# A change to a kernel

A Trainium2 kernel in raw Bass. Each change is traced through the code before it is run; then its result is given, and at the end why.

## The inputs

From the reference program:

~~~python
D_MODEL = 2048
BATCH = 1
SEQ = 256
DEPTH = 1
CTX_LEN = 256
GRID_W = 64
ATTN_HEADS = 8
ATTN_HEAD_DIM = 64
ATTN_VALUE_DIM = 2 * ATTN_HEAD_DIM
ATTN_WIDTH = ATTN_HEADS * ATTN_VALUE_DIM
QK_WIDTH = 2 * ATTN_HEADS * ATTN_HEAD_DIM
ROPE_THETA = 10000.0
Q_BLOCK = 128
POOL_WINDOWS = (2, 4, 8, 16)
POOL_GROUPS = len(POOL_WINDOWS)
POOL_WIDTH = D_MODEL // 2
POOL_GROUP_DIM = POOL_WIDTH // POOL_GROUPS
N_BRANCHES = 2
D_FF = 4 * D_MODEL
EPS = 1e-6
Q_OFF = 0
K_OFF = Q_OFF + QK_WIDTH
V_OFF = K_OFF + QK_WIDTH
P_OFF = V_OFF + ATTN_WIDTH
G_OFF = P_OFF + POOL_WIDTH
IN_WIDTH = G_OFF + N_BRANCHES * D_MODEL
DEPTH_2 = 2
N_MIXERS = 3
HEAD_DIM = 64
ROPE_DIM = HEAD_DIM // 4
ROPE_THETA_2 = 500000.0
NORM_EPS = 1e-5
A_HEADS = D_MODEL // HEAD_DIM
A_KV_HEADS = A_HEADS // 8
A_GROUP = A_HEADS // A_KV_HEADS
A_WIDTH = A_HEADS * HEAD_DIM
A_KV_WIDTH = A_KV_HEADS * HEAD_DIM
A_IN = 2 * A_WIDTH + 2 * A_KV_WIDTH
A_WINDOW = 128
A_QBLOCK = 128
B_HEADS = D_MODEL // HEAD_DIM
def setup_inputs(seed=0):
    out = dict(first_inputs(seed))
    for name, value in second_inputs(seed + 1).items():
        if name != "x":
            out[name + "_2"] = value
    return out
def setup_inputs(seed=0):
    import zlib
    import numpy as np
    out = dict(_drawn_inputs(seed))
    spreads = {}
    factors = {'q_norm_w': 4.414,
     'k_norm_w': 3.638,
     'lambda_q1': 8.0,
     'lambda_q2': 3.935,
     'norm_w_2': 8.0,
     'final_norm_w_2': 2.784,
     'a_sinks_2': 8.0,
     'b_cmp_k_pos_2': 8.0,
     'b_cmp_k_w1_2': 3.632,
     'b_cmp_k_w2_2': 3.637,
     'b_cmp_v_pos_2': 6.603}
    for name, (base, spread) in spreads.items():
        noise = np.random.default_rng([zlib.crc32(name.encode()), seed]).standard_normal(out[name].shape)
        drawn = base * np.exp(spread * noise) if base else spread * noise
        out[name] = __import__('jax').numpy.asarray(drawn.astype(out[name].dtype))
    for name, factor in factors.items():
        out[name] = (out[name] * factor).astype(out[name].dtype)
    return out
~~~

## The kernel

This version passes the check below. Parts that the changes do not touch are left out, as marked.

~~~python
from contextlib import ExitStack
import concourse.bass as bass
import concourse.mybir as mybir
import numpy as np
F32, F32R, I32 = mybir.dt.float32, mybir.dt.float32r, mybir.dt.int32
ACT = mybir.ActivationFunctionType
ALU = mybir.AluOpType
AX = mybir.AxisListType
P = 128
D = 2048
KT = D // P
NW = 512
UK = 4
L = 256
T = L // P
HEADS1, VD = 8, 128
W1 = 1024
EPS1, EPS2 = 1e-6, 1e-5
LAM_INIT = 0.8 - 0.6
HD = 64
KVG = 4
HG = 8
NC = 15
# ... lines 24 to 30 stand in the diff
UNITS = _g = 0
# ... lines 32 to 48 stand in the diff
          ("a", 8), ("b", 8)]
BUILD = {}
_b = 0
# ... lines 52 to 58 stand in the diff
OUT_ORDER = [(0, 0), (0, 1), (0, 2), (1, 0), (1, 1), (1, 2), (0, 3), (1, 3)] + [(n, k) for n in (2, 3) for k in range(4)]
OUT_DONE = {6: 0, 7: 1, 11: 2, 15: 3}
NEXT_ROWS = {9: (0, 1), 10: (2, 3), 13: (4, 5)}
FLAT = {n: i for i, n in enumerate(("a_k", "a_q0", "a_q1", "a_q2", "a_q3", "b_kc", "b_vc", "b_q0", "b_q1", "b_ks", "b_kw",
                                    "b_q2", "b_q3"))}
SMALL = 19
V_NORM1, V_NORM2, V_NORM_A, V_NORM_B, V_POOL, V_SUBLN, V_KPOS, V_VPOS, V_END = 0, 16, 32, 48, 64, 72, 73, 89, 105
# ... lines 66 to 70 left out
def dit_kernel(nc, a, out):
    ctx = ExitStack()
    sb = lambda n, s, d=F32: ctx.enter_context(nc.sbuf_tensor(n, s, d))
    sem = lambda n: ctx.enter_context(nc.semaphore(n))
    v3 = lambda ap, n: ap.rearrange("p (t n) -> p t n", n=n)
    raw = sb("raw", [P, 4, UK, NW])
    whi = sb("whi", [P, 2, UK, NW], F32R)
    wlo = sb("wlo", [P, 2, UK, NW], F32R)
    xhi = sb("xhi", [P, KT, L], F32R)
    xlo = sb("xlo", [P, KT, L], F32R)
    with nc.sbuf_tensor("hhi", [P, 8, L], F32R) as hhi, nc.sbuf_tensor("hlo", [P, 8, L], F32R) as hlo:
        pass
    qkv = sb("qkv", [P, 10240])
    with nc.sbuf_tensor("front", [P, 8192], F32), nc.sbuf_tensor("ghi", [P, KT, L], F32R) as ghi, \
            nc.sbuf_tensor("glo", [P, KT, L], F32R) as glo:
        pass
    with nc.sbuf_tensor("front2", [P, 12288], F32), nc.sbuf_tensor("chi", [P, 4, L], F32R) as chi, \
            nc.sbuf_tensor("clo", [P, 4, L], F32R) as clo:
        pass
    arena = sb("arena", [P, 16384])
    res, rows, big = arena[:, 0:4096], arena[:, 4096:8192], arena[:, 8192:16384]
    res3, rows3 = v3(res, D), v3(rows, D)
    ident = sb("ident", [P, P])
    cols1 = sb("cols1", [P, P])
    cols2 = sb("cols2", [P, V_END])
    modcol = sb("modcol", [P, 64])
    scale_x, shift_x = sb("scale_x", [P, KT]), sb("shift_x", [P, KT])
# ... lines 98 to 101 left out
    mean, rstd, neghalf = sb("mean", [P, 12]), sb("rstd", [P, 12]), sb("neghalf", [P, 12])
    lam = sb("lam", [P, 8])
# ... lines 104 to 115 left out
    scale_ctx, shift_ctx = big[:, 3648:3664], big[:, 3664:3680]
    junk = big[:, 4096:6144]
# ... lines 118 to 124 left out
    cflat = sb("cflat", [P, 2 * KT + 30])
# ... lines 126 to 186 left out
    acc = ctx.enter_context(nc.psum_tensor("acc", [P, 4, NW], F32))
    turn = ctx.enter_context(nc.psum_tensor("turn", [P, 2, NW], F32))
    aux = ctx.enter_context(nc.psum_tensor("aux", [P, 2, NW], F32))
    aux_flat = aux[:, :, :].rearrange("p b n -> p (b n)")
    turn_flat = turn[:, :, :].rearrange("p b n -> p (b n)")
    raw_in = [sem(f"raw_in{i}") for i in range(4)]
    hi_ready, lo_ready = sem("hi_ready"), sem("lo_ready")
    units_used, cond_used, shared_done = sem("units_used"), sem("cond_used"), sem("shared_done")
    acc_freed = sem("acc_freed")
    turned = sem("turned")
    hi_rounded, xt_ready = sem("hi_rounded"), sem("xt_ready")
    act_chain, dve_chain = sem("act_chain"), sem("dve_chain")
    params_in, setup_turned, cols_ready = sem("params_in"), sem("setup_turned"), sem("cols_ready")
    silu_exp, modw_ready = sem("silu_exp"), sem("modw_ready")
# ... lines 201 to 207 stand in the diff
    slab_ready, slab_turned, slabT_ready = sem("slab_ready"), sem("slab_turned"), sem("slabT_ready")
    scores1, max1, exp1, attn1 = sem("scores1"), sem("max1"), sem("exp1"), sem("attn1")
    attn_turned, attnT_ready, head_out, head_done = sem("attn_turned"), sem("attnT_ready"), sem("head_out"), sem("head_done")
    head_sq = sem("head_sq")
    y_done, y_ready, head_turned, headT_ready, up_hi, up_ready = (sem(n) for n in (
        "y_done", "y_ready", "head_turned", "headT_ready", "up_hi", "up_ready"))
    x_in, squared, res_done, norm_ready = (sem(n) for n in ("x_in", "squared", "res_done", "norm_ready"))
    zeroed, q_roped, sinks_set = sem("zeroed"), sem("q_roped"), sem("sinks_set")
    gT_ready, gates_turned = sem("gT_ready"), sem("gates_turned")
    weighted, final_act, final_dve = sem("weighted"), sem("final_act"), sem("final_dve")
    masks_in, roped, dup_ready, norm_set = (sem(n) for n in ("masks_in", "roped", "dup_ready", "norm_set"))
    flat_turned, flat_copied, norm_turned, norm_copied = (sem(n) for n in (
        "flat_turned", "flat_copied", "norm_turned", "norm_copied"))
    scored, topped, sink_set, exped, weighed, summed, round_summed, taken, gate_tanh, o_ready, o_hi = (sem(n) for n in (
        "scored", "topped", "sink_set", "exped", "weighed", "summed", "round_summed", "taken", "gate_tanh", "o_ready", "o_hi"))
    probs_turned = sem("probs_turned0"), sem("probs_turned1")
    probsT_ready = sem("probsT_act"), sem("probsT_dve")
    cmp_scored, cmp_topped, cmp_exped, cmp_weighed, cmp_pT_ready, v_wide_ready = (sem(n) for n in (
        "cmp_scored", "cmp_topped", "cmp_exped", "cmp_weighed", "cmp_pT_ready", "v_wide_ready"))
    cmp_w_in, blk_ready, hid_ready = (sem(n) for n in ("cmp_w_in", "blk_ready", "hid_ready"))
# ... lines 228 to 245 stand in the diff
            count[0] += 1
            ins.then_inc(signal, 1)
            eng.wait_ge(signal, plus(count[0], count[1], i))
        def looped(per, turns):
# ... lines 250 to 253 left out
                count[0], count[1] = start + per * turns, 0
            return end
        return link, looped
    block = ctx.enter_context(nc.Block())
# ... lines 258 to 264 stand in the diff
            if n >= 4:
                before = LOADS[0:n - 3]
                if before[-1] == "plain":
# ... lines 268 to 291 stand in the diff
                    load_unit(w[k * 512:(k + 1) * 512, c0 + j * NW:c0 + (j + 1) * NW])
        def output_blocks(w):
            for n, k in OUT_ORDER:
# ... lines 295 to 301 stand in the diff
        for h in range(HEADS1):
            for k in range(4):
                load_unit(a["w_in"][k * 512:(k + 1) * 512, 2 * D + h * NW:2 * D + (h + 1) * NW])
        for j in range(4):
            for k in range(4):
                up = (a["w_b_up"], a["w_a_up"])[k // 2]
                load_unit(up[(k % 2) * 512:(k % 2 + 1) * 512, j * NW:(j + 1) * NW])
# ... lines 309 to 328 left out
        for half in range(2):
            for t, through in enumerate((final_act, final_dve)):
                cols = slice(half * W1, (half + 1) * W1)
                sp.wait_ge(through, half + 1)
                sp.dma_start(out[t * P:(t + 1) * P, cols], rows3[:, t, cols]).then_inc(out_sent, 16)
        sp.wait_ge(out_sent, 64)
    @block.gpsimd
# ... lines 336 to 342 stand in the diff
            (vec2[V_NORM2:V_NORM_A, :], a["norm_mlp_w"].rearrange("(r n) -> r n", n=P)),
            (vec2[V_NORM_A:V_POOL, :], a["norm_w"].rearrange("l (r n) -> (l r) n", n=P)),
            (vec2[V_POOL:V_SUBLN, :], a["pool_scale"].rearrange("(r n) -> r n", n=P)),
            (vec2[V_SUBLN:V_KPOS, :], a["subln_w"].rearrange("(r n) -> r n", n=P)),
            (vec2[V_KPOS:V_VPOS, :], a["kpos"].rearrange("(l two) d -> l (two d)", two=2)),
            (vec2[V_VPOS:V_END, :], a["vpos"].rearrange("(l two) d -> l (two d)", two=2)),
            (qkw[:, 0, :], a["q_norm_w"].partition_broadcast(P)), (qkw[:, 1, :], a["k_norm_w"].partition_broadcast(P)),
            (rcos, a["c_cos"]), (rsin, a["c_sin"]), (invf[:, 0, :], a["c_invf"]),
            (pos2[:, :], a["positions"].rearrange("(t p) -> p t", p=P)),
            (sinks[:, :], a["sinks"].partition_broadcast(P)),
        ] + [(lamv[:, n, :], a[f"lam{n}"].partition_broadcast(P)) for n in range(4)]
        assert len(small) == SMALL
# ... lines 355 to 360 stand in the diff
            pool.tensor_tensor(rstd_o, mean_o, neghalf[:, 0:1], ALU.pow).then_inc(rstd_ready, 1)
# ... lines 362 to 368 stand in the diff
        pool.dma_start(poolw, a["pool_w"].rearrange("g (c p) n -> p g c n", p=P)).then_inc(pool_in, 16)
        root(RMS["att1"], 12)
        with pool.Fori(0, HEADS1 - 1) as h:
            root(RMS["att1"] + 1, 12, h, 3)
            root_of_output(RMS["att1"] + 2, h)
            root_of_output(RMS["att1"] + 3, h)
        root_of_output(RMS["att1"] + 22)
        root_of_output(RMS["att1"] + 23)
        pool.wait_ge(modcol_taken, 1 + CONDITIONS1 + 8)
        pool.dma_start(ga_b, a["b_mod"][2 * D:3 * D].partition_broadcast(P)).then_inc(bias_in, 16)
        pool.dma_start(gm_b, a["b_mod"][5 * D:6 * D].partition_broadcast(P)).then_inc(bias_in, 16)
        pool.dma_start(tab[:, 0:672], a["c_masks"]).then_inc(masks_in, 16)
        pool.wait_ge(acc_freed, GROUP["wo"])
        pool.dma_start(res3, a["x"].rearrange("(t p) n -> p t n", p=P)).then_inc(x_in, 16)
        root(RMS["mlp"], 2)
        pool.wait_ge(xt_ready, BUILD["hidden"])
        pool.memset(yacc, 0.0).then_inc(zeroed, 1)
        root(RMS["a"], 2)
        at = ATTN["a"]
        pool.wait_ge(sinks_set, 1)
        for q in range(ROUNDS * at["slots"]):
# ... lines 390 to 394 left out
            to = at["prob"][q % 2].rearrange("p (c u n) -> p c u n", c=2, u=2)[:, :, :, keys]
# ... lines 396 to 413 left out
    def _(act):
        for signal in (head_sq, exp1):
            act.sem_inc(signal, 1)
        link, looped = chained(act, act_chain)
        def split_halves(first, n, i=None, per=0, loads=0):
            loads = loads or per
            for k, half in ((h // 2, h % 2) for h in range(first, first + n)):
                if k < UNITS:
                    n = LOAD_OF_UNIT[k]
                    if half == 0:
                        act.wait_ge(raw_in[n % 4], plus(16 * (n // 4 + 1), 4 * loads, i))
                    if k >= 2:
                        act.wait_ge(units_used, plus(2 * k - 3 + half, 2 * per, i))
                    on = slice(half * UK // 2, (half + 1) * UK // 2)
                    act.activation(whi[:, k % 2, on], raw[:, n % 4, on], ACT.Copy).then_inc(hi_ready, 1)
        def split(u, n, i=None, per=0, loads=0):
            split_halves(2 * u, 2 * n, i, per, loads)
        def group_done(last, i=None, per=0):
# ... lines 432 to 434 left out
        def build(g, k, dst, scale=None, shift=None, i=None, per=0):
            bank = turn[:, g % 2, :]
# ... lines 437 to 444 left out
            else:
                if g % 8 >= 2:
                    act.wait_ge(xt_ready, g - 1)
# ... lines 448 to 452 left out
        act.dma_start(ident[:, :], a["c_ident"]).then_inc(c_in, 16)
        act.dma_start(vec1[96:112, :], a["c"].rearrange("(r n) -> r n", n=P)).then_inc(c_in, 16)
        act.dma_start(vec1[112:128, :], a["c_ctx"].rearrange("(r n) -> r n", n=P)).then_inc(c_in, 16)
        act.dma_start(vec1[0:96, :], a["b_mod"].rearrange("(r n) -> r n", n=P)).then_inc(c_in, 16)
        act.wait_ge(setup_turned, 1)
# ... lines 458 to 484 stand in the diff
            act.activation(dst.rearrange("p k n -> p (k n)"), mtmp[:, n % 2, :], ACT.Copy).then_inc(hi_rounded, 1)
        def take_product(p):
            front_done(act, p)
            act.activation(front_destination(p), banks(p), ACT.Copy).then_inc(acc_freed, 1)
# ... lines 489 to 508 stand in the diff
                    if b in (2, 4):
                        copy_front_condition(2 * (quarter + 1) + (b == 4))
# ... lines 511 to 517 stand in the diff
                    act.activation(rops[:, :, :], ang, ACT.Sin)
                    act.activation(ropc[:, :, :], angk, ACT.Sin).then_inc(sin_done, 1)
                if quarter == 3 and b in (3, 4):
                    for n in range(2 * (b - 3), 2 * (b - 3) + 2):
# ... lines 522 to 531 left out
        def copy_head(h):
            act.wait_ge(head_turned, h + 1)
            act.activation(heads[:, h, :], aux[:, 1, 256:512], ACT.Copy, scale=cols2[:, V_SUBLN:V_SUBLN + 1]).then_inc(headT_ready, 1)
        def round_up(g):
            src = dT[:, 2 * g:2 * g + 2, :] if g < 4 else heads[:, 2 * g - 8:2 * g - 6, :]
# ... lines 537 to 611 left out
        def quarter(e, u0, b0, last=False):
# ... lines 613 to 671 left out
        def attention(name):
# ... lines 673 to 676 left out
            def exponentials(q):
# ... lines 678 to 682 left out
                for c in range(2):
                    for u in range(2):
# ... lines 685 to 687 left out
                        ins = act.activation(x, x, ACT.Exp, scale=-1.0, bias=m8[:, q % 2, k:k + 1],
                                             accum_out=s8[:, q % 2, k:k + 1])
# ... lines 690 to 747 left out
        def step(kind, n):
# ... lines 749 to 757 left out
            elif kind == "turn_hidden":
# ... lines 759 to 761 left out
                else:
                    for k in range(2):
                        src = aux[:, 1, k * 60:(k + 1) * 60].rearrange("p (g n) -> p g n", g=KVG)
# ... lines 765 to 794 left out
        for half in range(2):
            part = rows3[:, 0, half * W1:(half + 1) * W1]
            act.activation(part, part, ACT.Copy, scale=rstd[:, 0:1]).then_inc(final_act, 1)
    @block.vector
    def _(dve):
        dve.sem_inc(modcol_taken, 1)
        link, looped = chained(dve, dve_chain)
        bc = lambda ap, shape: ap.to_broadcast(shape)
        def split_halves(first, n, i=None, per=0):
            for k, half in ((h // 2, h % 2) for h in range(first, first + n)):
                if k < UNITS:
                    on = slice(half * UK // 2, (half + 1) * UK // 2)
                    dve.wait_ge(hi_ready, plus(2 * k + 1 + half, 2 * per, i))
                    dve.tensor_tensor(wlo[:, k % 2, on], raw[:, LOAD_OF_UNIT[k] % 4, on], whi[:, k % 2, on].bitcast(F32), ALU.subtract)\
                       .then_inc(lo_ready, 1)
        def split(u, n, i=None, per=0):
            split_halves(2 * u, 2 * n, i, per)
        def group_done(last, i=None, per=0):
# ... lines 813 to 815 left out
        def build(g, k, hi, lo, scale=None, shift=False, i=None, per=0):
            dve.wait_ge(hi_rounded, plus(g + 1, per, i))
            bank = turn[:, g % 2, :]
            flat = lambda x: x[:, k:k + 2, :].rearrange("p k n -> p (k n)")
            if shift:
                dve.tensor_tensor(flat(lo), mtmp[:, g % 2, :], flat(hi).bitcast(F32), ALU.subtract).then_inc(xt_ready, 1)
            elif scale is None:
                dve.tensor_tensor(flat(lo), bank, flat(hi).bitcast(F32), ALU.subtract).then_inc(xt_ready, 1)
            else:
# ... lines 825 to 827 left out
                ins.then_inc(xt_ready, 1)
        def left_operand_of_conditions():
            sc = silu_c[:, :, :].rearrange("p c k -> p k c")
            dve.memset(cflat[:, 2 * KT:], 0.0).then_inc(modw_ready, 1)
            dve.tensor_copy(cvec, sc).then_inc(modw_ready, 1)
        def mean_of_blocks(sums, eps):
            dve.wait_ge(sumsq_ready, sums)
            link(dve.tensor_reduce(mean[:, 0:T], sq_part, AX.X, ALU.add))
# ... lines 836 to 872 stand in the diff
            dve.wait_ge(params_in, 16 * SMALL)
            for n in range(2):
                ins = dve.tensor_tensor_reduce(out=big[:, 3680:3744], in0=lamv[:, 2 * n, :], in1=lamv[:, 2 * n + 1, :], scale=1.0,
                                               scalar=0.0, op0=ALU.mult, op1=ALU.add, accum_out=lam[:, n:n + 1])
                link(ins) if n == 0 else ins.then_inc(lam_sum, 1)
            for n in range(2):
                w = qkw[:, n, :].rearrange("p (f two d) -> p f two d", f=2, two=2)
# ... lines 880 to 900 left out
        def mean_squares(h, i):
            src = qk6[:, :, bass.ds(h * P, P)]
            link(dve.tensor_tensor(slab, src, src, ALU.mult), i)
            link(dve.tensor_reduce(mean[:, 0:12], slab.rearrange("p s (c d) -> p (s c) d", c=2), AX.X, ALU.add), i)
            dve.tensor_scalar(mean[:, 0:12], mean[:, 0:12], 1.0 / HD, EPS1, ALU.mult, ALU.add).then_inc(mean_ready, 1)
        def prepare(h, i, root):
            src = qk6[:, :, bass.ds(h * P, P)]
            dve.wait_ge(rstd_ready, root)
            link(dve.tensor_tensor(pairs_of(slab), pairs_of(src),
                                   bc(rstd[:, 0:12].rearrange("p (s c) -> p s c", c=2).unsqueeze(3), [P, 6, 2, HD]), ALU.mult), i)
            sw = sinw.rearrange("p s (f two d) -> p s f two d", f=2, two=2)
            for c in range(2):
                for two in range(2):
                    ins = dve.tensor_tensor(halves(slab2)[:, :, c, :, two, :], halves(slab)[:, :, c, :, 1 - two, :],
                                            sw[:, :, :, two, :], ALU.mult)
            link(ins, i)
# ... lines 917 to 935 stand in the diff
                    if b in (3, 5):
                        take_front_condition(2 * (quarter + 1) + (b == 5))
# ... lines 938 to 951 stand in the diff
        u0 = UNIT["att"]
        def low_up(g):
            dve.wait_ge(up_hi, g + 1)
            src = dT[:, 2 * g:2 * g + 2, :] if g < 4 else heads[:, 2 * g - 8:2 * g - 6, :]
            dve.tensor_tensor(xlo[:, 2 * g:2 * g + 2, :], src, xhi[:, 2 * g:2 * g + 2, :].bitcast(F32), ALU.subtract).then_inc(up_ready, 1)
        def head(h, i, last=False):
            def probabilities(t):
                dve.wait_ge(scores1, plus(t + 1, T, h))
                link(dve.tensor_reduce(lam[:, 0:2], turn[:, :, :], AX.X, ALU.max), i)
                dve.tensor_scalar(lam[:, 0:2], lam[:, 0:2], -(HD ** -0.5), None, ALU.mult).then_inc(max1, 1)
# ... lines 962 to 966 left out
            def output(t):
                root = RMS["att1"] + (2 if last else 3) + t
# ... lines 969 to 1010 left out
        def add_condition(b):
            dve.wait_ge(modcol_ready, 1 + CONDITIONS1 + 8 + b + 1)
            part = (ga_b, gm_b)[b // 4][:, (b % 4) * NW:(b % 4 + 1) * NW]
# ... lines 1014 to 1054 left out
        def quarter(e, u0, g0, b0, s0, last=False):
            def square(n):
                dve.wait_ge(acc_freed, plus(g0 + n + 1, 6, e))
                part = hid[:, :, n * NW:(n + 1) * NW]
# ... lines 1059 to 1071 left out
            for n in range(4):
# ... lines 1073 to 1079 left out
                part = yacc[:, :, cols]
# ... lines 1081 to 1114 left out
        def twice(src):
            src = src.rearrange("p t (g d) -> p t g d", g=KVG)
# ... lines 1117 to 1133 left out
        def attention(name):
# ... lines 1135 to 1142 left out
                dve.tensor_tensor(v3(at["half"][g], L), acc[:, 2:4, :].rearrange("p b (c n) -> p (b c) n", c=2),
                                  bc(at["norm"].unsqueeze(1), [P, 4, L]), ALU.mult).then_inc(acc_freed, 1)
# ... lines 1145 to 1196 left out
            def compressed_maxima(n):
                t = n % T
                sc = heads_cmp(cmp_p[n % 2])
# ... lines 1200 to 1207 left out
            def compressed_weights(n):
                g, t = divmod(n, T)
                sc = heads_cmp(cmp_p[n % 2])
# ... lines 1211 to 1246 left out
        def add_output(name, n):
            part = res3[:, :, n * NW:(n + 1) * NW]
# ... lines 1249 to 1322 left out
        for half in range(2):
            part = rows3[:, 1, half * W1:(half + 1) * W1]
            dve.tensor_scalar(part, part, rstd[:, 1:2], None, ALU.mult).then_inc(final_dve, 1)
    @block.tensor
    def _(pe):
        for signal, n in ((modcol_ready, 1), (slab_turned, 1)):
            pe.sem_inc(signal, n)
        def multiply(u, k, k_units, bank0, k_first=0, hi=xhi, lo=xlo, i=None, per=0, tiles=range(UK), used=True):
            for kk in tiles:
                if kk % 2 == 0:
                    pe.wait_ge(lo_ready, plus(2 * u + 1 + kk // 2, 2 * per, i))
                kt = k_first + UK * k + kk
                w_hi, w_lo = whi[:, u % 2, kk], wlo[:, u % 2, kk]
                for t in range(T):
                    bank = acc[:, bank0 + t, :]
                    tok = slice(t * P, (t + 1) * P)
                    pe.matmul(bank, hi[:, kt, tok], w_hi, start=kt == k_first, stop=False, skip_group_check=True)
                    pe.matmul(bank, hi[:, kt, tok], w_lo, start=False, stop=False, skip_group_check=True)
                    mm = pe.matmul(bank, lo[:, kt, tok], w_hi, start=False, stop=kt == k_first + UK * k_units - 1,
                                   skip_group_check=True)
                if kk % 2 == 1 and used:
                    mm.then_inc(units_used, 1)
            return mm
        def product(u0, g, k_units, k_first=0, hi=xhi, lo=xlo, built=None, i=None, per=0, g_count=0, g_per=0):
# ... lines 1347 to 1352 left out
        def condition(c, k, bank, i=None, per=0, loads=0):
            n = LOAD_OF_COND[c]
            pe.wait_ge(raw_in[n % 4], plus(16 * (n // 4 + 1), 4 * loads, i))
            for kk in range(UK):
                kt = UK * k + kk
                mm = pe.matmul(bank[32 * kk:32 * (kk + 1), :], cflat[:, 2 * kt:2 * kt + 32], raw[:, n % 4, kk],
                               start=k == 0, stop=k == 3, tile_position=(0, 32 * kk))
            mm.then_inc(cond_used, 1)
# ... lines 1361 to 1367 stand in the diff
            for s in range(4):
# ... lines 1369 to 1380 stand in the diff
            for g in pairs:
                n = (BUILD[name] if name in BUILD else name) + g
                if ready is not None:
                    ready(g)
                if n >= 2:
                    pe.wait_ge(xt_ready, plus(n - 1, per, i))
# ... lines 1387 to 1391 left out
        def built(name, i=None, per=0):
            return lambda k: pe.wait_ge(xt_ready, plus(BUILD[name] + 2 * k + 2, per, i))
        def first_group(name, build, src, hi=xhi, lo=xlo, ready=None):
# ... lines 1395 to 1412 left out
        pe.wait_ge(c_in, 64)
        pe.transpose(aux[:, 0, 0:P], vec1, ident[:, :]).then_inc(setup_turned, 1)
        pe.wait_ge(modw_ready, 2)
        for c in range(4):
            front_condition(c)
# ... lines 1418 to 1440 stand in the diff
            if quarter < 3:
# ... lines 1442 to 1456 stand in the diff
                    else:
                        pe.wait_ge(xt_ready, BUILD["mix"])
                    for c in range(2):
                        s = 2 * n + c
# ... lines 1461 to 1579 left out
        def quarter(e, u0, g0, b0, s0, first=False, last=False):
# ... lines 1581 to 1655 left out
        def multiply_out(name, i, tiles=range(UK)):
# ... lines 1657 to 1801 left out
        for kt in range(KT):
# ... lines 1803 to 1874 left out
    half = HD // 2
    inv = (f(10000.0) ** (-np.arange(0, half, 2, dtype=f) / f(half))).astype(f)
    tok = np.arange(L)
# ... lines 1878 to 1881 left out
        for tiles in (slice(0, 2), slice(2, 4)):
# ... lines 1883 to 1887 left out
    k1, k2 = np.arange(P), np.arange(L)
# ... lines 1889 to 1925 left out
~~~

## The check

Each version is built for the chip and then run in the instruction-level simulator with its race detector on. The run must end, and the outputs must be finite and agree with the reference within bounds. A version can fail by a data race, a semaphore race, a deadlock, NaN or inf, wrong values, a read of memory that it has not written, or a refusal by the build. The simulator fills memory that was never written with NaN and refuses most reads of bytes that still belong to an earlier tile.

## Change 1, to the kernel above

~~~diff
--- before.py
+++ after.py
@@ -24,7 +24,7 @@
 NEG = -1.0e30
 B_GATES = 96
 ROT = 8
-PHASES = [("front", 32, 48), ("att", 32, 8), ("up", 16, 8), ("wo", 16, 4),
+PHASES = [("front", 32, 60), ("att", 32, 8), ("up", 16, 8), ("wo", 16, 4),
           ("mlp", 128, 48), ("a_in", 20, 5), ("a_z", 16, 4), ("a_out", 16, 4), ("b_att", 29, 8), ("b_z", 16, 4),
           ("b_out", 16, 4)]
 UNIT, GROUP = {}, {}
@@ -32,17 +32,26 @@
 for _name, _nu, _ng in PHASES:
     UNIT[_name], GROUP[_name] = UNITS, _g
     UNITS, _g = UNITS + _nu, _g + _ng
+WIDE = "uqkv"
 FRONT = [("u", 0), ("u", 1), ("k", 0), ("k", 1), ("q", 0), ("q", 1), ("v", 0), ("v", 1)]
 FRONT_COLS = {"q": 0, "k": W1, "v": 2 * W1, "u": 3 * W1}
+WIDE_PRODUCTS = [(b, name, j, rows, (j, rows) == (1, int(name in "kv"))) for b, name in enumerate(WIDE)
+                 for rows in range(2 if name in "kv" else 1) for j in range(2)]
+FRONT_PRODUCTS = [(b, name, j, rows, rows == int(name in "kv")) for b, (name, j) in enumerate(FRONT)
+                  for rows in range(2 if name in "kv" else 1)]
+PRODUCTS = [(4 * part + p[0],) + p[1:] for part in range(2) for p in WIDE_PRODUCTS] + \
+           [(8 * quarter + p[0],) + p[1:] for quarter in range(1, 4) for p in FRONT_PRODUCTS]
+WIDE_CONDITIONS = {1: 1, 3: 1, 7: 2, 13: 2, 15: 2, 17: 2, 19: 2}
 FRONT_CONDITIONS = (1, 1, 2, 2, 2, 0, 0, 0)
-FRONT_PRODUCTS = [(b, rows) for b, (name, _) in enumerate(FRONT) for rows in range(2 if name in "kv" else 1)]
 CONDITIONS1 = 8
 COND = {"front": 0, "att": 32, "up": 64, "wo": 80}
-CONDITIONS_FIRST = 8
-CONDITIONS_AT = [n for _ in range(3) for n in FRONT_CONDITIONS] + 8 * [0] + 64 * [1]
+CONDITIONS_FIRST = 4
+CONDITIONS_AT = 8 * [0] + 2 * list(FRONT_CONDITIONS) + 8 * [0] + 64 * [1]
+CONDITIONS_LOADED = {u + 2: n for u, n in enumerate(CONDITIONS_AT) if u >= 8}
+CONDITIONS_LOADED.update({1: 1, 2: 1, 3: 2, 5: 2, 6: 2, 7: 2, 8: 2})
 LOADS = CONDITIONS_FIRST * ["mod"]
 for _u in range(UNITS):
-    LOADS += ["plain"] + (CONDITIONS_AT[_u - 2] * ["mod"] if 2 <= _u < len(CONDITIONS_AT) + 2 else [])
+    LOADS += ["plain"] + CONDITIONS_LOADED.get(_u, 0) * ["mod"]
 LOAD_OF_UNIT = [n for n, kind in enumerate(LOADS) if kind == "plain"]
 LOAD_OF_COND = [n for n, kind in enumerate(LOADS) if kind == "mod"]
 BUILDS = [("front", 16), ("mix", 8), ("mlp", 8), ("hidden", 32),
@@ -52,7 +61,7 @@
 for _name, _nb in BUILDS:
     BUILD[_name] = _b
     _b += _nb
-RMS = {"rows": 0, "att1": 1, "mlp": 25, "a": 26, "b": 27, "final": 28}
+RMS = {"rows": 0, "ctx": 1, "att1": 2, "mlp": 26, "a": 27, "b": 28, "final": 29}
 ATTN = {"a": {"slots": 2, "halves": 2, "slot0": 0, "round0": 0, "group0": 0, "z": "a_z", "out": "a_out"},
         "b": {"slots": 4, "halves": 1, "slot0": 16, "round0": 8, "group0": KVG, "z": "b_z", "out": "b_out"}}
 ROUNDS = 8
@@ -201,7 +210,7 @@
     sumsq_ready, mean_ready, rstd_ready = sem("sumsq_ready"), sem("mean_ready"), sem("rstd_ready")
     normed, normed_act = sem("normed"), sem("normed_act")
     modcol_ready, modcol_taken = sem("modcol_ready"), sem("modcol_taken")
-    modrow_ready, bias_in, c_in, rows_in = sem("modrow_ready"), sem("bias_in"), sem("c_in"), sem("rows_in")
+    modrow_ready, bias_in, c_in, rows_in, ctx_in = (sem(n) for n in ("modrow_ready", "bias_in", "c_in", "rows_in", "ctx_in"))
     cond_ready, lam_done, sin_arg, sin_done = sem("cond_ready"), sem("lam_done"), sem("sin_arg"), sem("sin_done")
     lam_sum, half_set = sem("lam_sum"), sem("half_set")
     pool_in, pooled, pooled_copied = sem("pool_in"), sem("pooled"), sem("pooled_copied")
@@ -228,18 +237,18 @@
     gelu_x, gelu_arg, gelu_tanh, gelu_done, hT_turned, hT_ready, cmp_out, cmp_stored = (sem(n) for n in (
         "gelu_x", "gelu_arg", "gelu_tanh", "gelu_done", "hT_turned", "hT_ready", "cmp_out", "cmp_stored"))
     gated, fin_in, out_sent = sem("gated"), sem("fin_in"), sem("out_sent")
+    eighths = lambda x: x.rearrange("p k (c d) -> p (k c) d", c=2)
     def front_destination(p):
-        b, rows = FRONT_PRODUCTS[p % 12]
-        name, j = FRONT[b]
+        _, name, j, rows, _ = PRODUCTS[p]
         return front_out[name, rows][:, :, j * NW:(j + 1) * NW]
     def front_done(eng, p):
-        (quarter, n) = divmod(p, 12)
-        b, rows = FRONT_PRODUCTS[n]
-        if FRONT[b][0] in "kv" and rows == 0:
-            before = [c for c, r in FRONT_PRODUCTS[:n] if r == 0 and FRONT[c][0] in "kv"]
-            eng.wait_ge(shared_done, 4 * quarter + len(before) + 1)
+        u, *_, last = PRODUCTS[p]
+        if last:
+            eng.wait_ge(units_used, 2 * u + 2)
         else:
-            eng.wait_ge(units_used, 2 * (8 * quarter + b) + 2)
+            eng.wait_ge(shared_done, sum(not x[4] for x in PRODUCTS[:p + 1]))
+    def front_pair(n):
+        return (n % 2, n // 2) if n < 4 else (n // 2 % 2, 2 * (n // 4) + n % 2)
     def chained(eng, signal):
         count = [0, 0]
         def link(ins, i=None):
@@ -258,7 +267,7 @@
     @block.sync
     def _(sp):
         count = {"load": 0, "plain": 0, "mod": 0}
-        def load(kind, src, narrow=False):
+        def load(kind, src, narrow=False, to=None):
             n = count["load"]
             assert LOADS[n] == kind
             count["load"], count[kind] = n + 1, count[kind] + 1
@@ -268,24 +277,28 @@
                     sp.wait_ge(lo_ready, 2 * before.count("plain"))
                 else:
                     sp.wait_ge(cond_used, before.count("mod"))
-            to = raw[:, n % 4].rearrange("p k (c n) -> p (k c) n", n=P) if narrow else raw[:, n % 4]
-            sp.dma_start(to, src.rearrange("(k p) n -> p k n", p=P)).then_inc(raw_in[n % 4], 16)
+            place = raw[:, n % 4]
+            if narrow:
+                place = place.rearrange("p k (c n) -> p (k c) n", n=P)
+            elif to is not None:
+                place = to(place)
+            sp.dma_start(place, src.rearrange("(k p) n -> p k n", p=P)).then_inc(raw_in[n % 4], 16)
         def load_condition():
             c = count["mod"]
             k, b = c % 4, c // 4
             if c < COND["att"]:
-                c0 = (0 if b % 2 else D) + b // 2 * NW
+                c0 = k // 2 * D + b * 256
+                return load("mod", a["w_mod"][k % 2 * W1:(k % 2 + 1) * W1, c0:c0 + 256], to=eighths)
             elif c < COND["up"]:
                 c0 = 3 * D + (b - 8) * NW
             else:
                 c0 = (2 * D, 5 * D)[(b - 16) // 4] + b % 4 * NW
             load("mod", a["w_mod"][k * 512:(k + 1) * 512, c0:c0 + NW])
-        def load_unit(src, narrow=False):
+        def load_unit(src, narrow=False, to=None):
             u = count["plain"]
-            load("plain", src, narrow)
-            if 2 <= u < len(CONDITIONS_AT) + 2:
-                for _ in range(CONDITIONS_AT[u - 2]):
-                    load_condition()
+            load("plain", src, narrow, to)
+            for _ in range(CONDITIONS_LOADED.get(u, 0)):
+                load_condition()
         def column_blocks(w, blocks, c0=0):
             for j in range(blocks):
                 for k in range(4):
@@ -295,7 +308,11 @@
                 load_unit(w[k * 512:(k + 1) * 512, n * NW:(n + 1) * NW])
         for _ in range(CONDITIONS_FIRST):
             load_condition()
-        for quarter in range(4):
+        for part in range(2):
+            for name in WIDE:
+                c0 = FRONT_COLS[name]
+                load_unit(a["w_in"][part * 256:(part + 1) * 256, c0:c0 + W1], to=lambda x: x.rearrange("p (k c) n -> p k (c n)", k=2))
+        for quarter in range(1, 4):
             for name, j in FRONT:
                 c0 = FRONT_COLS[name] + j * NW
                 load_unit(a["w_in"][quarter * 512:(quarter + 1) * 512, c0:c0 + NW])
@@ -336,7 +353,6 @@
     def _(pool):
         pool.memset(neghalf[:, :], -0.5).then_inc(half_set, 1)
         pool.dma_start(res3, a["x"].rearrange("(t p) n -> p t n", p=P)).then_inc(rows_in, 16)
-        pool.dma_start(rows3, a["ctx"].rearrange("(t p) n -> p t n", p=P)).then_inc(rows_in, 16)
         small = [
             (sel[:, :], a["c_sel"]),
             (vec2[V_NORM1:V_NORM2, :], a["norm_attn_w"].rearrange("(r n) -> r n", n=P)),
@@ -355,6 +371,8 @@
         for dst, src in small:
             slow = {"allow_slow_non_contiguous": True} if dst.dtype == I32 else {}
             pool.dma_start(dst, src, **slow).then_inc(params_in, 16)
+        pool.wait_ge(raw_in[3], 16)
+        pool.dma_start(rows3, a["ctx"].rearrange("(t p) n -> p t n", p=P)).then_inc(ctx_in, 16)
         pool.wait_ge(half_set, 1)
         def root_of_output(n, i=None):
             pool.wait_ge(mean_ready, plus(n + 1, 3, i))
@@ -362,7 +380,8 @@
         def root(n, width, i=None, per=0):
             pool.wait_ge(mean_ready, plus(n + 1, per, i))
             pool.tensor_tensor(rstd[:, 0:width], mean[:, 0:width], neghalf[:, 0:width], ALU.pow).then_inc(rstd_ready, 1)
-        root(RMS["rows"], 4)
+        root(RMS["rows"], 2)
+        root(RMS["ctx"], 4)
         pool.wait_ge(turned, BUILD["mix"])
         pool.dma_start(band, a["c_band"]).then_inc(pool_in, 16)
         pool.wait_ge(pooled, 4)
@@ -458,27 +477,30 @@
         act.activation(cols1[:, :], aux[:, 0, 0:P], ACT.Copy).then_inc(cols_ready, 1)
         act.wait_ge(cols_ready, 1)
         act.activation(silu_c[:, :, :].rearrange("p c k -> p (c k)"), cols1[:, 96:128], ACT.Silu).then_inc(silu_exp, 1)
-        act.wait_ge(rows_in, 32)
-        for i in range(4):
-            if i > 0:
-                act.wait_ge(sumsq_ready, i)
-            act.activation(junk, arena[:, i * D:(i + 1) * D], ACT.Square, accum_out=lam[:, 4 + i:5 + i]).then_inc(sumsq_ready, 1)
+        def sum_squares(rows):
+            act.wait_ge((rows_in, ctx_in)[rows], 16)
+            for i in (2 * rows, 2 * rows + 1):
+                if i > 0:
+                    act.wait_ge(sumsq_ready, i)
+                act.activation(junk, arena[:, i * D:(i + 1) * D], ACT.Square, accum_out=lam[:, 4 + i:5 + i]).then_inc(sumsq_ready, 1)
+        sum_squares(0)
         def copy_front_condition(m):
             act.wait_ge(cond_used, 4 * m + 4)
             act.wait_ge(modcol_ready, 1 + m)
             act.activation(modrow1, aux[:, 0, :], ACT.Copy).then_inc(modrow_ready, 1)
         def front_build(n):
-            quarter, rows, pair = n // 4, n // 2 % 2, n % 2
+            rows, pair = front_pair(n)
             scale, shift = ((scale_x, shift_x), (scale_ctx, shift_ctx))[rows]
-            dst = (xhi[:, 4 * quarter + 2 * pair:4 * quarter + 2 * pair + 2, :], chi[:, 2 * pair:2 * pair + 2, :])[rows]
+            local = 2 * (pair % 2)
+            dst = (xhi[:, 2 * pair:2 * pair + 2, :], chi[:, local:local + 2, :])[rows]
             act.wait_ge(turned, n + 1)
-            act.wait_ge(cond_ready, quarter + 1)
+            act.wait_ge(cond_ready, pair + 1)
             if n >= 2:
                 act.wait_ge(xt_ready, n - 1)
-            if rows:
-                act.wait_ge(units_used, 16 * quarter)
+            if rows and n >= 4:
+                act.wait_ge(units_used, 16 * (n // 4))
             for c in range(2):
-                kt = 4 * quarter + 2 * pair + c
+                kt = 2 * pair + c
                 ins = act.activation(mtmp[:, n % 2, c * L:(c + 1) * L], turn[:, n % 2, c * L:(c + 1) * L], ACT.Identity,
                                      scale=scale[:, kt:kt + 1], bias=shift[:, kt:kt + 1])
             link(ins)
@@ -489,20 +511,37 @@
         copy_front_condition(0)
         act.wait_ge(setup_turned, 2)
         act.activation(cols2[:, :], turn[:, 0, 0:V_END], ACT.Copy).then_inc(cols_ready, 1)
+        front_build(0)
+        split(0, 2)
+        take_product(0)
+        take_product(1)
+        split(2, 1)
+        sum_squares(1)
+        take_product(2)
+        take_product(3)
+        split(3, 1)
+        front_build(1)
+        for p in range(4, 8):
+            take_product(p)
+        split(4, 1)
         copy_front_condition(1)
-        front_build(0)
-        split_halves(0, 1)
-        front_build(1)
-        split_halves(1, 3)
-        for quarter in range(4):
+        for p in range(8, 11):
+            take_product(p)
+        front_build(2)
+        take_product(11)
+        split(5, 2)
+        front_build(3)
+        copy_front_condition(2)
+        split(7, 1)
+        copy_front_condition(3)
+        split(8, 1)
+        front_build(4)
+        front_build(5)
+        split(9, 1)
+        for quarter in range(1, 4):
             for b in range(8):
                 u = 8 * quarter + b
-                products = [12 * quarter + p for p, (c, _) in enumerate(FRONT_PRODUCTS) if c == b]
-                if quarter == 0 and len(products) == 2:
-                    take_product(products[0])
                 split(u + 2, 1)
-                if quarter == 0:
-                    take_product(products[-1])
                 if b < 2:
                     front_build(4 * quarter + 2 + b)
                 if quarter < 3:
@@ -511,7 +550,7 @@
                     if b == 6:
                         for n in range(2):
                             front_build(4 * (quarter + 1) + n)
-                if quarter == 1 and b == 0:
+                if quarter == 2 and b == 0:
                     act.wait_ge(lam_sum, 1)
                     act.activation(lam[:, 2:4], lam[:, 0:2], ACT.Exp).then_inc(lam_done, 1)
                     act.wait_ge(sin_arg, 1)
@@ -836,37 +875,40 @@
             dve.tensor_scalar(mean[:, 0:T], mean[:, 0:T], 1.0 / D, eps, ALU.mult, ALU.add).then_inc(mean_ready, 1)
         dve.wait_ge(silu_exp, 1)
         left_operand_of_conditions()
-        dve.wait_ge(sumsq_ready, 4)
-        dve.tensor_scalar(mean[:, 0:4], lam[:, 4:8], 1.0 / D, EPS1, ALU.mult, ALU.add).then_inc(mean_ready, 1)
-        dve.wait_ge(rstd_ready, 1)
-        for i in range(4):
-            part = arena[:, i * D:(i + 1) * D]
-            dve.tensor_scalar(part, part, rstd[:, i:i + 1], None, ALU.mult).then_inc(normed, 1)
+        def norm_rows(rows):
+            two = slice(2 * rows, 2 * rows + 2)
+            dve.wait_ge(sumsq_ready, 2 * rows + 2)
+            dve.tensor_scalar(mean[:, two], lam[:, 4 + 2 * rows:6 + 2 * rows], 1.0 / D, EPS1, ALU.mult, ALU.add).then_inc(mean_ready, 1)
+            dve.wait_ge(rstd_ready, rows + 1)
+            for i in (2 * rows, 2 * rows + 1):
+                part = arena[:, i * D:(i + 1) * D]
+                dve.tensor_scalar(part, part, rstd[:, i:i + 1], None, ALU.mult).then_inc(normed, 1)
+        norm_rows(0)
         mc = modcol[:, :].rearrange("p (s c) -> p c s", c=2)
         def take_front_condition(m):
-            quarter, shift = divmod(m, 2)
-            at = (0 if shift else 32) + 8 * quarter
+            k0, k1 = 2 * m, 2 * m + 2
             dve.wait_ge(modcol_ready, 1 + m + 1)
-            dve.tensor_copy(modcol[:, at:at + 8], aux[:, 1, 0:8]).then_inc(modcol_taken, 1)
-            if shift:
-                k0, k1 = 4 * quarter, 4 * quarter + 4
-                dve.wait_ge(modcol_taken, 1 + m + 1)
-                dve.wait_ge(cols_ready, 2)
-                for c, (sc, sh) in enumerate(((scale_x, shift_x), (scale_ctx, shift_ctx))):
-                    link(dve.tensor_tensor(sc[:, k0:k1], mc[:, c, 16 + k0:16 + k1], cols1[:, 16 + k0:16 + k1], ALU.add))
-                    link(dve.scalar_tensor_tensor(sc[:, k0:k1], sc[:, k0:k1], 1.0, cols2[:, V_NORM1 + k0:V_NORM1 + k1], ALU.add,
-                                                  ALU.mult))
-                    ins = dve.tensor_tensor(sh[:, k0:k1], mc[:, c, k0:k1], cols1[:, k0:k1], ALU.add)
-                ins.then_inc(cond_ready, 1)
+            dve.tensor_copy(modcol[:, :].rearrange("p (h s) -> p h s", h=2)[:, :, 4 * m:4 * m + 4],
+                            aux[:, 1, 0:8].rearrange("p (h s) -> p h s", h=2)).then_inc(modcol_taken, 1)
+            dve.wait_ge(modcol_taken, 1 + m + 1)
+            dve.wait_ge(cols_ready, 2)
+            for c, (sc, sh) in enumerate(((scale_x, shift_x), (scale_ctx, shift_ctx))):
+                link(dve.tensor_tensor(sc[:, k0:k1], mc[:, c, 16 + k0:16 + k1], cols1[:, 16 + k0:16 + k1], ALU.add))
+                link(dve.scalar_tensor_tensor(sc[:, k0:k1], sc[:, k0:k1], 1.0, cols2[:, V_NORM1 + k0:V_NORM1 + k1], ALU.add,
+                                              ALU.mult))
+                ins = dve.tensor_tensor(sh[:, k0:k1], mc[:, c, k0:k1], cols1[:, k0:k1], ALU.add)
+            ins.then_inc(cond_ready, 1)
         def front_build(n):
-            to = 2 * (n % 2) + (0 if n // 2 % 2 else 4 * (n // 4))
-            hi, lo = (chi, clo) if n // 2 % 2 else (xhi, xlo)
+            rows, pair = front_pair(n)
+            to = 2 * (pair % 2) if rows else 2 * pair
+            hi, lo = (chi, clo) if rows else (xhi, xlo)
             dve.wait_ge(hi_rounded, n + 1)
             flat = lambda x: x[:, to:to + 2, :].rearrange("p k n -> p (k n)")
             dve.tensor_tensor(flat(lo), mtmp[:, n % 2, :], flat(hi).bitcast(F32), ALU.subtract).then_inc(xt_ready, 1)
         def add_product(p):
             front_done(dve, p)
-            dve.wait_ge(acc_freed, p - 11)
+            before = max(n for n, x in enumerate(PRODUCTS[:p]) if x[1:4] == PRODUCTS[p][1:4])
+            dve.wait_ge(acc_freed, max(before + 1, 12))
             dst = front_destination(p)
             dve.tensor_tensor(dst, banks(p), dst, ALU.add).then_inc(acc_freed, 1)
         def tables():
@@ -917,19 +959,42 @@
             link(dve.tensor_tensor(pairs_of(slab), pairs_of(slab), bc(cosw.unsqueeze(2), [P, 6, 2, HD]), ALU.mult), i)
             dve.tensor_tensor(slab, slab, slab2, ALU.add).then_inc(slab_ready, 1)
         take_front_condition(0)
+        front_build(0)
+        split(0, 3)
+        norm_rows(1)
+        split(3, 1)
+        front_build(1)
+        split(4, 1)
         take_front_condition(1)
-        front_build(0)
-        split_halves(0, 1)
-        front_build(1)
-        split_halves(1, 3)
-        for quarter in range(4):
+        front_build(2)
+        split(5, 1)
+        add_product(12)
+        add_product(13)
+        split(6, 1)
+        front_build(3)
+        add_product(14)
+        add_product(15)
+        split(7, 1)
+        add_product(16)
+        take_front_condition(2)
+        for p in range(17, 20):
+            add_product(p)
+        split(8, 1)
+        add_product(20)
+        take_front_condition(3)
+        add_product(21)
+        front_build(4)
+        add_product(22)
+        front_build(5)
+        add_product(23)
+        split(9, 1)
+        for quarter in range(1, 4):
             for b in range(8):
-                products = [12 * quarter + p for p, (c, _) in enumerate(FRONT_PRODUCTS) if c == b]
-                if quarter and len(products) == 2:
+                products = [12 * quarter + 12 + p for p, x in enumerate(FRONT_PRODUCTS) if x[0] == b]
+                if len(products) == 2:
                     add_product(products[0])
                 split(8 * quarter + b + 2, 1)
-                if quarter:
-                    add_product(products[-1])
+                add_product(products[-1])
                 if b < 2:
                     front_build(4 * quarter + 2 + b)
                 if quarter < 3:
@@ -938,14 +1003,14 @@
                     if b == 6:
                         for n in range(2):
                             front_build(4 * (quarter + 1) + n)
-                if quarter == 0 and b == 4:
+                if quarter == 1 and b == 5:
                     tables()
-                if quarter == 1 and b == 1:
+                if quarter == 2 and b == 1:
                     dve.wait_ge(lam_done, 1)
                     link(dve.tensor_tensor(lam[:, 4:5], lam[:, 2:3], lam[:, 3:4], ALU.subtract))
                     link(dve.tensor_scalar(lam[:, 5:6], lam[:, 4:5], LAM_INIT, None, ALU.add))
                 if quarter == 3 and b == 5:
-                    dve.wait_ge(acc_freed, 12 * quarter + 8)
+                    dve.wait_ge(acc_freed, 12 * quarter + 20)
                     mean_squares(0, None)
                 if quarter == 3 and b == 6:
                     prepare(0, None, RMS["att1"] + 1)
@@ -1361,7 +1426,15 @@
         def front_condition(c):
             if c % 4 == 0:
                 pe.wait_ge(modrow_ready, c // 4)
-            condition(COND["front"] + c, c % 4, aux[:, 0, :])
+            n = LOAD_OF_COND[c]
+            which, half = c % 4 // 2, c % 2
+            pe.wait_ge(raw_in[n % 4], 16 * (n // 4 + 1))
+            for kk in range(8):
+                kt, strip = 8 * half + kk, kk % 4
+                mm = pe.matmul(aux[32 * strip:32 * (strip + 1), 0, which * 256:(which + 1) * 256], cflat[:, 2 * kt:2 * kt + 32],
+                               eighths(raw[:, n % 4])[:, kk], start=half == 0 and kk < 4, stop=half == 1 and kk >= 4,
+                               tile_position=(0, 32 * strip))
+            mm.then_inc(cond_used, 1)
         def front_columns(m):
             pe.wait_ge(modrow_ready, m + 1)
             pe.wait_ge(modcol_taken, 1 + m)
@@ -1369,12 +1442,15 @@
                 mm = pe.matmul(aux[:, 1, 2 * s:2 * s + 2], modrow1[:, s * P:(s + 1) * P], sel[:, P:P + 2], start=True, stop=True)
             mm.then_inc(modcol_ready, 1)
         def front_rows(n):
-            quarter, src, pair = n // 4, (res3, rows3)[n // 2 % 2], n % 2
+            rows, pair = front_pair(n)
+            src = (res3, rows3)[rows]
+            if n < 2:
+                pe.wait_ge(normed, 2 * n + 2)
             if n >= 2:
                 pe.wait_ge(xt_ready, n - 1)
             for k in range(2):
                 for t in range(T):
-                    kt = 4 * quarter + 2 * pair + k
+                    kt = 2 * pair + k
                     mm = pe.transpose(turn[:, n % 2, k * L + t * P:k * L + (t + 1) * P], src[:, t, kt * P:(kt + 1) * P], ident[:, :])
             mm.then_inc(turned, 1)
         def turn_rows(name, src, pairs=range(8), i=None, per=0, ready=None):
@@ -1418,23 +1494,43 @@
         pe.wait_ge(params_in, 16 * SMALL)
         front_columns(0)
         pe.transpose(turn[:, 0, 0:V_END], vec2[0:V_END, :], ident[0:V_END, 0:V_END]).then_inc(setup_turned, 1)
-        for c in range(4):
-            front_condition(4 + c)
-        pe.wait_ge(normed, 4)
         pe.wait_ge(cols_ready, 2)
         front_rows(0)
-        front_rows(1)
-        front_columns(1)
-        next_condition = 8
-        for p, (quarter, (b, rows)) in enumerate((q, x) for q in range(4) for x in FRONT_PRODUCTS):
-            shared, u = FRONT[b][0] in "kv", 8 * quarter + b
+        next_condition = 4
+        for p, (u, name, j, rows, last) in enumerate(PRODUCTS[:24]):
             if p >= 2:
                 pe.wait_ge(acc_freed, p - 1)
+            part, bank0 = p // 12, 2 * (p % 2)
+            hi, lo = (chi, clo) if rows else (xhi, xlo)
+            pe.wait_ge(xt_ready, 2 * part + rows + 1)
+            for k in range(2):
+                pe.wait_ge(lo_ready, 2 * u + k + 1)
+                kt = 2 * part + k
+                w_hi, w_lo = whi[:, u % 2, 2 * k + j], wlo[:, u % 2, 2 * k + j]
+                for t in range(T):
+                    bank, tok = acc[:, bank0 + t, :], slice(t * P, (t + 1) * P)
+                    pe.matmul(bank, hi[:, kt, tok], w_hi, start=k == 0, stop=False, skip_group_check=True)
+                    pe.matmul(bank, hi[:, kt, tok], w_lo, start=False, stop=False, skip_group_check=True)
+                    mm = pe.matmul(bank, lo[:, kt, tok], w_hi, start=False, stop=k == 1, skip_group_check=True)
+            if last:
+                mm.then_inc(units_used, 2)
+            else:
+                mm.then_inc(shared_done, 1)
+            for _ in range(WIDE_CONDITIONS.get(p, 0)):
+                front_condition(next_condition)
+                next_condition += 1
+            if p in (8, 16, 20):
+                front_columns((8, 16, 20).index(p) + 1)
+            if p in (3, 10, 13, 21, 22):
+                front_rows((3, 10, 13, 21, 22).index(p) + 1)
+        for p, (quarter, (b, name, _, rows, last)) in enumerate(((q, x) for q in range(1, 4) for x in FRONT_PRODUCTS), 24):
+            u = 8 * quarter + b
+            pe.wait_ge(acc_freed, p - 1)
             for part in range(2):
                 pe.wait_ge(xt_ready, 4 * quarter + 2 * rows + part + 1)
                 hi, lo, k_first = (chi, clo, 0) if rows else (xhi, xlo, 4 * quarter)
-                mm = multiply(u, 0, 1, 2 * (p % 2), k_first, hi, lo, tiles=(2 * part, 2 * part + 1), used=rows == shared)
-            if shared and rows == 0:
+                mm = multiply(u, 0, 1, 2 * (p % 2), k_first, hi, lo, tiles=(2 * part, 2 * part + 1), used=last)
+            if not last:
                 mm.then_inc(shared_done, 1)
             if b < 2:
                 front_rows(4 * quarter + 2 + b)
@@ -1442,15 +1538,15 @@
                 if (b, rows) == (6, 0):
                     front_rows(4 * (quarter + 1))
                     front_rows(4 * (quarter + 1) + 1)
-                if rows == shared:
+                if last:
                     if b in (3, 5):
                         front_columns(2 * (quarter + 1) + (b == 5))
                     for _ in range(FRONT_CONDITIONS[b]):
                         front_condition(next_condition)
                         next_condition += 1
-            elif rows == shared and b in (3, 4):
+            elif last and b in (3, 4):
                 pe.wait_ge(pool_in, 16)
-                pe.wait_ge(acc_freed, 12 * quarter + 2)
+                pe.wait_ge(acc_freed, 12 * quarter + 14)
                 for n in range(2 * (b - 3), 2 * (b - 3) + 2):
                     if n >= 2:
                         pe.wait_ge(pooled_copied, n - 1)
~~~

### Trace

1. Hunks in order.
- Constants: front groups 48→60; `WIDE_PRODUCTS`, `PRODUCTS` and `CONDITIONS_LOADED` are new; `CONDITIONS_FIRST` 8→4.
- `RMS`: a `ctx` entry, later ones move by 1.
- Semaphore `ctx_in`.
- `front_destination`, `front_done`, `front_pair`, `eighths`.
- SP: reshaped condition loads and eight wide units.
- Pool: ctx DMA moves behind `raw_in[3]`; two roots.
- ACT: `sum_squares` in two halves, hand-ordered front.
- DVE: `norm_rows`, one take per condition group, hand-ordered front, `tables` later.
- PE: 256-column conditions in `aux[:, 0]`, 24 wide products in `acc`, then quarters 1 to 3.

2. Counts. Each part has u 2, q 2, k 4, v 4 = 12 products. Two parts and three quarters of 12 give 60, which is `GROUP["att"]`. Units: 4+4+24 = 32. Conditions: 4 + (1+1+2+2+2+2+2) + 16 = 32 = `COND["att"]`. Front loads stay 64, so the slot phase at "att" is kept.

3. Layout of a wide unit. 256 rows by 1024 columns enter raw as `p (k c) n -> p k (c n)`, both sides [128,2,1024], so tile 2k+c. PE reads `whi[:, u % 2, 2 * k + j]`; half k holds tiles 2k, 2k+1, matching `lo_ready >= 2u+k+1`. kt = 2·part+k covers 0..3, and quarter 1 starts at row 512, kt 4.

4. Conditions. `eighths` gives [128,8,256]; the source is 1024 rows by 256 columns. Does a second `start` in bank 0 lose the first sums? c=2 starts at columns 256:512 after c=1 closed 0:256. The Trainium skill's PSUM page says the clear takes written bits over bank × quadrant and leaves data, so the finished shift half survives. `front_columns` yields s = 0,1 shift and 2,3 scale; the `h=2` view puts them at 4m and 32+4m of `modcol`, which are chunks 2m, 2m+1 and 16+2m, 17+2m. `cond_ready` reaches pair+1 per group, as ACT waits.

5. Build numbering. `front_pair`: 0→(0,0), 1→(1,0), 2→(0,1), 3→(1,1), 4→(0,2), 5→(0,3), 6→(1,2). PE waits `2 * part + rows + 1` = 1,2,3,4: exact. chi is overwritten first at n=6, after `units_used >= 16` (units 0..7). Builds 1 and 3 fill separate halves.

6. Does the late `junk` write hit live data? The releases put the front scratch at the arena's base if addresses are reused: chi and clo then sit at 12288..14336, which is `big[:, 4096:6144]`, exactly junk. The first chi build is n=1. It waits `turned >= 2`, PE's `front_rows(1)` waits `normed >= 4`, and that needs `sumsq_ready >= 4`, so all four squares have ended. Build 0 writes only xhi. Anything used throughout the front, such as u, cannot share bytes with the live chi; the hidden layout is not otherwise guessed.

7. Norms. `root(RMS["ctx"], 4)` rewrites `rstd[:, 0:2]`. Could DVE still read it? `normed` 2 leads to front_rows(0), ACT build 0, `hi_rounded`, DVE build 0, then `norm_rows(1)` raises `mean_ready` to 2. The readers are ordered before it. att1 = 2 gives `rstd_ready >= 3` in `prepare`: rows, ctx, att1.

8. Pool waits `raw_in[3] >= 16`. Load 7 shares that slot but is issued after `cond_used >= 4`, hence after load 3 landed; no partial mix can satisfy the wait. ctx then lands in rows3, guarded by `ctx_in`.

9. SP order: m0-3, u0, u1, m4, u2, m5, u3, m6, m7, u4, u5, m8, m9, u6, m10, m11, u7, m12, m13, u8, m14, m15, u9, u10. Samples: load 8 (m5) waits lo_ready 2, load 12 (u4) waits cond_used 6, load 17 (m10) waits lo_ready 12, load 24 (m15) waits cond_used 13.

10. Start-up trip. PE does c0-3, columns 0, rows 0, then p0, p1 with `lo_ready` from u0. ACT takes 0 and 1 and splits u2 after p1 adds 2 to `units_used`. c4 has load 6. p2, p3 need acc_freed 1, 2. c5 needs load 8, available. `front_rows(1)` needs the ctx norm: ACT squares precede take 2, and DVE norms follow split u2. No cycle.

11. Middle trip. p4..p7 use u2; p6 needs acc_freed 5 and xt_ready 2. c6, c7 need loads 10, 11 (cond_used 5, lo_ready 6). After p8, columns 1 waits `modrow_ready` 2; ACT gets there after take 7 and split u4. p10 needs take 8, behind the same copy. Rows 2 gives build 2, with `cond_ready` 2 from DVE. p11 needs take 9, ahead of build 2. p12 needs xt_ready 3 and take 10; p13 needs take 11.

12. Second part. p14 needs add 12, and DVE reaches it after split 5. c10, c11 precede p16 and use loads 17, 18. Columns 2 needs copy 2, which ACT reaches after splits 5, 6 (u4 used at p13) and build 3 (rows 3 after p13). p18 needs add 16, behind DVE split 7; ACT splits u7 once u5 is used at p15. c14, c15 precede p20; columns 3 after p20 needs copy 3 at cond_used 16. DVE split 8 needs u6 used at p19; p20 needs add 18 and p21 needs add 19, both before it. p23 needs add 21, after take 3, already fed by columns 3. p24 needs add 22, xt_ready 5 and 6. Split 9 needs u7 used at p23. The chain advances.

13. Do ACT and DVE increments of `acc_freed` mix? `max(before + 1, 12)` makes DVE wait for all twelve ACT takes before product 12 raises it to 13. The same line orders each addition after the earlier write of its destination. PE's `p - 1` frees the same bank pair.

14. Last trip. Quarter 3 holds 48..59. u is complete at 50, the PE wait 12·3+14. q and k are complete at 56, the DVE wait 12·3+20. PE's `last` replaces `rows == shared` with the same truth. `tables` at quarter 1 b=5 precedes ACT's sine wait in quarter 2.

15. `mm.then_inc(units_used, 2)` is the one unusual operand. The Trainium skill's overview says compute semaphores move by 1; the printed lines do not show the builder's treatment of 2. Numerically it satisfies both half waits, 2k−3 and 2k−2, since it fires after every reader of the unit. No printed line rejects it, so it remains a residual doubt.

16. Forecast: no fault follows from the printed lines. The riskiest access is the late junk write over chi and clo; `pe.wait_ge(normed, 2 * n + 2)` for n=1 closes it. The increment by 2 and hidden storage are what could still upset a pass.

Verdict before the run: it passes the check (chance of passing: 83 in 100).

### Result

The version passed the check. It also gave the right result on a Trainium2 chip.

## Why change 1 passed

A near version failed with a semaphore race:

~~~text
SemaphoreRace: Activation (I-1074) waits for semaphore $130 rows_in >= 16, which can be met by Pool (I-926) (incremented it to 16) and also by Pool (I-947) (incremented it to 32): on hardware the wait may pass after either.
~~~

From that version to this one:

~~~diff
--- before.py
+++ after.py
@@ -211,5 +211,5 @@
     normed, normed_act = sem("normed"), sem("normed_act")
     modcol_ready, modcol_taken = sem("modcol_ready"), sem("modcol_taken")
-    modrow_ready, bias_in, c_in, rows_in = sem("modrow_ready"), sem("bias_in"), sem("c_in"), sem("rows_in")
+    modrow_ready, bias_in, c_in, rows_in, ctx_in = (sem(n) for n in ("modrow_ready", "bias_in", "c_in", "rows_in", "ctx_in"))
     cond_ready, lam_done, sin_arg, sin_done = sem("cond_ready"), sem("lam_done"), sem("sin_arg"), sem("sin_done")
     lam_sum, half_set = sem("lam_sum"), sem("half_set")
@@ -373,5 +373,5 @@
             pool.dma_start(dst, src, **slow).then_inc(params_in, 16)
         pool.wait_ge(raw_in[3], 16)
-        pool.dma_start(rows3, a["ctx"].rearrange("(t p) n -> p t n", p=P)).then_inc(rows_in, 16)
+        pool.dma_start(rows3, a["ctx"].rearrange("(t p) n -> p t n", p=P)).then_inc(ctx_in, 16)
         pool.wait_ge(half_set, 1)
         def root_of_output(n, i=None):
@@ -479,5 +479,5 @@
         act.activation(silu_c[:, :, :].rearrange("p c k -> p (c k)"), cols1[:, 96:128], ACT.Silu).then_inc(silu_exp, 1)
         def sum_squares(rows):
-            act.wait_ge(rows_in, 16 * rows + 16)
+            act.wait_ge((rows_in, ctx_in)[rows], 16)
             for i in (2 * rows, 2 * rows + 1):
                 if i > 0:
~~~

The place most likely to break is the split of the row loads. The earlier kernel put both Pool DMAs on `rows_in` but waited once for the total, `act.wait_ge(rows_in, 32)`, so landing order did not matter. Now `sum_squares(0)` starts on the x rows alone, while the ctx DMA is issued behind `pool.wait_ge(raw_in[3], 16)`. That wait orders the ctx DMA after load 3, not after the x rows have landed.

The near version kept both DMAs on `rows_in` and waited for `16 * rows + 16`. Its message names the result: Activation (I-1074) waits for 16, which Pool (I-926) or Pool (I-947) can meet. The three differing places are the semaphore, the ctx DMA's increment and this wait. With `(rows_in, ctx_in)[rows]` each semaphore has one DMA, so 16 means that its own rows have landed.

The rule comes from the message and from the Trainium skill's DMA page, which says that DMAs are not ordered in completion and that two in flight on one semaphore can fill each other's count. Pool's own wait on `raw_in[3]` is safe: load 7 shares that semaphore but first waits for `cond_used` 4, which follows load 3.

The trace in hindsight. The forecast was right. Step 8 touches the deciding point with "guarded by `ctx_in`", yet argues only the `raw_in[3]` wait; it never says why a shared `rows_in` with a wait for 16 would race.

Step 6 is false in "Build 0 writes only xhi": ACT's build also writes `mtmp[:, 0, :]`, and DVE's writes xlo. It also rests on the left-out placement of mtmp and on address reuse.

The result settles step 15's doubt: the increment by 2 on `units_used` was accepted, and the chip run was right too.

To carry over. When one wait for the total of two DMAs is split so that work starts on the first, check that each DMA has its own semaphore, or that the second is issued only after the first has landed.
